# Start-up and tail rescheduling: earlier first projection, table and engine warm-ups, split final residual add

A Trainium2 kernel in raw Bass, reviewed for correctness before it was run.

## The reference

~~~python
import jax, jax.numpy as jnp
from jax import lax
import numpy as np
D_MODEL = 2048
BATCH = 1
SEQ = 256
DEPTH = 1
CHUNK = 64
Q_BLOCK = 128
ROPE_THETA = 500000.0
ROPE_FRACTION = 4
NORM_EPS = 1e-6
ATTN_HEAD_DIM = 128
ATTN_WIDTH = D_MODEL // 2
ATTN_HEADS = ATTN_WIDTH // ATTN_HEAD_DIM
ATTN_KV_HEADS = max(1, ATTN_HEADS // 4)
KV_WIDTH = ATTN_KV_HEADS * ATTN_HEAD_DIM
IDX_HEADS = 8
IDX_HEAD_DIM = 64
TOPK_MAX = 256
RWKV_HEAD_DIM = 64
RWKV_WIDTH = D_MODEL - ATTN_WIDTH
RWKV_HEADS = RWKV_WIDTH // RWKV_HEAD_DIM
DECAY_LORA = 64
ICLR_LORA = 64
GATE_LORA = 64
GN_EPS = 64e-5
MIX_WIDTH = ATTN_WIDTH + RWKV_WIDTH
D_FF = 5632
PROJ_SPLITS = (ATTN_WIDTH, KV_WIDTH, KV_WIDTH,
               IDX_HEADS * IDX_HEAD_DIM, IDX_HEAD_DIM, IDX_HEADS,
               RWKV_WIDTH, RWKV_WIDTH, RWKV_WIDTH,
               DECAY_LORA, ICLR_LORA, GATE_LORA)
PROJ_WIDTH = sum(PROJ_SPLITS)
kernel_name = 'hymba_dsa_rwkv7_macaron_block'
def rms_norm(x, g):
    x32 = x.astype(jnp.float32)
    y = x32 * lax.rsqrt(jnp.mean(x32 * x32, axis=-1, keepdims=True) + NORM_EPS)
    return (y * g.astype(jnp.float32)).astype(x.dtype)
def swiglu(x, w_gate, w_up, w_down):
    return (jax.nn.silu(x @ w_gate) * (x @ w_up)) @ w_down
def rope_partial(x, pos):
    dh = x.shape[-1]
    rot = dh // ROPE_FRACTION
    half = rot // 2
    inv_freq = ROPE_THETA ** (-(jnp.arange(half, dtype=jnp.float32) * 2.0 / rot))
    ang = pos.astype(jnp.float32)[:, None] * inv_freq[None, :]
    cos = jnp.cos(ang)[None, :, None, :]
    sin = jnp.sin(ang)[None, :, None, :]
    x32 = x.astype(jnp.float32)
    x1, x2, rest = x32[..., :half], x32[..., half:rot], x32[..., rot:]
    out = jnp.concatenate([x1 * cos - x2 * sin, x2 * cos + x1 * sin, rest], axis=-1)
    return out.astype(x.dtype)
def split_columns(u):
    idx = [int(v) for v in np.cumsum(PROJ_SPLITS)[:-1]]
    return jnp.split(u, idx, axis=-1)
def dsa_attention(q, k, v, qi, ki, wi):
    B, S = q.shape[0], q.shape[1]
    G, R, Dh = ATTN_KV_HEADS, ATTN_HEADS // ATTN_KV_HEADS, ATTN_HEAD_DIM
    k_sel = min(TOPK_MAX, S // 4)
    nblk = S // Q_BLOCK
    key_chunk = jnp.arange(S) // CHUNK
    idx_scale = (IDX_HEADS ** -0.5) * (IDX_HEAD_DIM ** -0.5)
    att_scale = Dh ** -0.5
    ki32 = ki.astype(jnp.float32)
    def to_blocks(a):
        return jnp.moveaxis(a.reshape((B, nblk, Q_BLOCK) + a.shape[2:]), 1, 0)
    qb = to_blocks(q.reshape(B, S, G, R, Dh))
    qib = to_blocks(qi)
    wib = to_blocks(wi)
    tb = jnp.arange(S).reshape(nblk, Q_BLOCK)
    def block(args):
        q_blk, qi_blk, wi_blk, t_blk = args
        s_idx = jnp.einsum('bqhd,bsd->bqhs', qi_blk.astype(jnp.float32), ki32)
        score = jnp.einsum('bqh,bqhs->bqs', wi_blk.astype(jnp.float32) * idx_scale,
                           jax.nn.relu(s_idx))
        q_chunk = t_blk // CHUNK
        admissible = key_chunk[None, :] <= q_chunk[:, None]
        score = jnp.where(admissible[None], score, -jnp.inf)
        _, sel = lax.top_k(score, k_sel)
        valid = (sel // CHUNK) <= q_chunk[None, :, None]
        k_g = jax.vmap(lambda kb, ib: kb[ib])(k, sel)
        v_g = jax.vmap(lambda vb, ib: vb[ib])(v, sel)
        s = jnp.einsum('bqgrd,bqngd->bqgrn', q_blk.astype(jnp.float32),
                       k_g.astype(jnp.float32)) * att_scale
        s = jnp.where(valid[:, :, None, None, :], s, -jnp.inf)
        p = jax.nn.softmax(s, axis=-1)
        o = jnp.einsum('bqgrn,bqngd->bqgrd', p, v_g.astype(jnp.float32))
        return o.astype(q.dtype)
    out = lax.map(block, (qb, qib, wib, tb))
    return jnp.moveaxis(out, 0, 1).reshape(B, S, ATTN_WIDTH)
def token_shift_lerp(p, mu):
    prev = jnp.pad(p, ((0, 0), (1, 0), (0, 0)))[:, :-1]
    return p + (prev - p) * mu
def rwkv7_time_mix(r_p, k_p, v_p, wd_p, ad_p, gd_p, mu_r, mu_k, mu_v, mu_w, mu_a, mu_g,
                   w0, w2, a0, a2, g2, k_k, k_a, r_k, gn_gain, gn_bias):
    B, S = r_p.shape[0], r_p.shape[1]
    H, N = RWKV_HEADS, RWKV_HEAD_DIM
    dt = r_p.dtype
    r = token_shift_lerp(r_p, mu_r)
    k = token_shift_lerp(k_p, mu_k)
    v = token_shift_lerp(v_p, mu_v)
    xw = token_shift_lerp(wd_p, mu_w)
    xa = token_shift_lerp(ad_p, mu_a)
    xg = token_shift_lerp(gd_p, mu_g)
    w = -jax.nn.softplus(-(w0 + jnp.tanh(xw) @ w2)) - 0.5
    decay = jnp.exp(-jnp.exp(w.astype(jnp.float32)))
    a = jax.nn.sigmoid((a0 + xa @ a2).astype(jnp.float32))
    g = jax.nn.sigmoid(xg) @ g2
    hd = lambda t: t.reshape(B, S, H, N).astype(jnp.float32)
    r, k, v, a, decay = hd(r), hd(k), hd(v), hd(a), hd(decay)
    kk = k * k_k.reshape(H, N).astype(jnp.float32)
    kk = kk / jnp.maximum(jnp.sqrt(jnp.sum(kk * kk, axis=-1, keepdims=True)), 1e-12)
    k = k * (1.0 + (a - 1.0) * k_a.reshape(H, N).astype(jnp.float32))
    def step(state, xs):
        r_t, w_t, k_t, v_t, a_t, b_t = xs
        sa = jnp.einsum('bhvk,bhk->bhv', state, a_t)
        state = (state * w_t[:, :, None, :] + sa[..., None] * b_t[:, :, None, :]
                 + v_t[..., None] * k_t[:, :, None, :])
        y_t = jnp.einsum('bhvk,bhk->bhv', state, r_t)
        return state, y_t
    tf = lambda t: jnp.moveaxis(t, 1, 0)
    state0 = jnp.zeros((B, H, N, N), jnp.float32)
    _, y = lax.scan(step, state0, (tf(r), tf(decay), tf(k), tf(v), tf(-kk), tf(kk * a)))
    y = jnp.moveaxis(y, 0, 1)
    mean = jnp.mean(y, axis=-1, keepdims=True)
    var = jnp.mean(jnp.square(y - mean), axis=-1, keepdims=True)
    y = ((y - mean) * lax.rsqrt(var + GN_EPS)).reshape(B, S, RWKV_WIDTH)
    y = y * gn_gain.astype(jnp.float32) + gn_bias.astype(jnp.float32)
    bonus = jnp.sum(r * k * r_k.astype(jnp.float32), axis=-1, keepdims=True) * v
    y = y + bonus.reshape(B, S, RWKV_WIDTH)
    return (y * g.astype(jnp.float32)).astype(dt)
def setup_inputs(seed: int = 0) -> dict:
    key = jax.random.key(seed)
    ks = iter(jax.random.split(key, 40))
    L, D, F = DEPTH, D_MODEL, D_FF
    nrm = lambda shape, scale: jax.random.normal(next(ks), shape, jnp.float32) * scale
    gain = lambda shape: 1.0 + nrm(shape, 0.02)
    unif = lambda shape, lo, hi: jax.random.uniform(next(ks), shape, jnp.float32, lo, hi)
    return {
        'x': nrm((BATCH, SEQ, D), 1.0),
        'ffn1_norm': gain((L, D)),
        'ffn1_w_gate': nrm((L, D, F), D ** -0.5),
        'ffn1_w_up': nrm((L, D, F), D ** -0.5),
        'ffn1_w_down': nrm((L, F, D), F ** -0.5),
        'mix_norm': gain((L, D)),
        'w_in': nrm((L, D, PROJ_WIDTH), D ** -0.5),
        'w_out': nrm((L, MIX_WIDTH, D), MIX_WIDTH ** -0.5),
        'rwkv_mu_r': unif((L, RWKV_WIDTH), 0.0, 1.0),
        'rwkv_mu_k': unif((L, RWKV_WIDTH), 0.0, 1.0),
        'rwkv_mu_v': unif((L, RWKV_WIDTH), 0.0, 1.0),
        'rwkv_mu_w': unif((L, DECAY_LORA), 0.0, 1.0),
        'rwkv_mu_a': unif((L, ICLR_LORA), 0.0, 1.0),
        'rwkv_mu_g': unif((L, GATE_LORA), 0.0, 1.0),
        'rwkv_w0': unif((L, RWKV_WIDTH), -6.5, -1.5),
        'rwkv_w2': nrm((L, DECAY_LORA, RWKV_WIDTH), 0.1 * DECAY_LORA ** -0.5),
        'rwkv_a0': nrm((L, RWKV_WIDTH), 0.1),
        'rwkv_a2': nrm((L, ICLR_LORA, RWKV_WIDTH), 0.1 * ICLR_LORA ** -0.5),
        'rwkv_g2': nrm((L, GATE_LORA, RWKV_WIDTH), GATE_LORA ** -0.5),
        'rwkv_k_k': 0.85 + nrm((L, RWKV_WIDTH), 0.02),
        'rwkv_k_a': gain((L, RWKV_WIDTH)),
        'rwkv_r_k': nrm((L, RWKV_HEADS, RWKV_HEAD_DIM), 0.1),
        'rwkv_gn_gain': gain((L, RWKV_WIDTH)),
        'rwkv_gn_bias': nrm((L, RWKV_WIDTH), 0.02),
        'ffn2_norm': gain((L, D)),
        'ffn2_w_gate': nrm((L, D, F), D ** -0.5),
        'ffn2_w_up': nrm((L, D, F), D ** -0.5),
        'ffn2_w_down': nrm((L, F, D), F ** -0.5),
        'final_norm': gain((D,)),
    }
def reference(x, ffn1_norm, ffn1_w_gate, ffn1_w_up, ffn1_w_down, mix_norm, w_in, w_out,
              rwkv_mu_r, rwkv_mu_k, rwkv_mu_v, rwkv_mu_w, rwkv_mu_a, rwkv_mu_g,
              rwkv_w0, rwkv_w2, rwkv_a0, rwkv_a2, rwkv_g2, rwkv_k_k, rwkv_k_a, rwkv_r_k,
              rwkv_gn_gain, rwkv_gn_bias, ffn2_norm, ffn2_w_gate, ffn2_w_up, ffn2_w_down,
              final_norm):
    B, S, _ = x.shape
    pos = jnp.arange(S)
    h = x
    for l in range(DEPTH):
        h = h + 0.5 * swiglu(rms_norm(h, ffn1_norm[l]), ffn1_w_gate[l], ffn1_w_up[l], ffn1_w_down[l])
        u = rms_norm(h, mix_norm[l]) @ w_in[l]
        q, k, v, qi, ki, wi, rr, rk, rv, wd, ad, gd = split_columns(u)
        q = rope_partial(q.reshape(B, S, ATTN_HEADS, ATTN_HEAD_DIM), pos)
        k = rope_partial(k.reshape(B, S, ATTN_KV_HEADS, ATTN_HEAD_DIM), pos)
        v = v.reshape(B, S, ATTN_KV_HEADS, ATTN_HEAD_DIM)
        qi = rope_partial(qi.reshape(B, S, IDX_HEADS, IDX_HEAD_DIM), pos)
        ki = rope_partial(ki.reshape(B, S, 1, IDX_HEAD_DIM), pos)[:, :, 0]
        attn_out = dsa_attention(q, k, v, qi, ki, wi)
        rwkv_out = rwkv7_time_mix(rr, rk, rv, wd, ad, gd,
                                  rwkv_mu_r[l], rwkv_mu_k[l], rwkv_mu_v[l],
                                  rwkv_mu_w[l], rwkv_mu_a[l], rwkv_mu_g[l],
                                  rwkv_w0[l], rwkv_w2[l], rwkv_a0[l], rwkv_a2[l], rwkv_g2[l],
                                  rwkv_k_k[l], rwkv_k_a[l], rwkv_r_k[l],
                                  rwkv_gn_gain[l], rwkv_gn_bias[l])
        h = h + jnp.concatenate([attn_out, rwkv_out], axis=-1) @ w_out[l]
        h = h + 0.5 * swiglu(rms_norm(h, ffn2_norm[l]), ffn2_w_gate[l], ffn2_w_up[l], ffn2_w_down[l])
    return rms_norm(h, final_norm)
_drawn_inputs = setup_inputs
def setup_inputs(seed=0):
    import zlib
    import numpy as np
    out = dict(_drawn_inputs(seed))
    spreads = {}
    factors = {'ffn1_norm': 3.605,
     'rwkv_mu_w': 30.126,
     'rwkv_mu_a': 8.0,
     'rwkv_w2': 8.0,
     'rwkv_a0': 3.741,
     'rwkv_a2': 3.377,
     'rwkv_k_k': 35.358,
     'rwkv_k_a': 7.746,
     'rwkv_gn_gain': 30.077,
     'rwkv_gn_bias': 31.214,
     'ffn2_norm': 7.645,
     'final_norm': 7.469}
    for name, (base, spread) in spreads.items():
        noise = np.random.default_rng([zlib.crc32(name.encode()), seed]).standard_normal(out[name].shape)
        drawn = base * np.exp(spread * noise) if base else spread * noise
        out[name] = __import__('jax').numpy.asarray(drawn.astype(out[name].dtype))
    for name, factor in factors.items():
        out[name] = (out[name] * factor).astype(out[name].dtype)
    return out
~~~

## The kernel before

This version passed the check below.

Parts that the change does not touch are left out, as marked.

~~~python
from contextlib import ExitStack
import numpy as np
import concourse.bass as bass
from concourse import mybir
F32 = mybir.dt.float32
F32R = mybir.dt.float32r
ALU = mybir.AluOpType
ACT = mybir.ActivationFunctionType
AX = mybir.AxisListType
P = 128
D = 2048
S = 256
TB = S // P
F = 5632
COLS = 512
KD = D // P
KF = F // P
NORM_EPS = 1e-6
AW = 1024
RW = 1024
NT = RW // P
SLOTS = 4
KT = 2
GD = KD // KT
GF = KF // KT
FC = F // COLS
DC = D // COLS
MIX_GROUPS = 11 * GD + DC * GD
AH = 8
KVW = 256
ATT_SCALE = float(P) ** -0.5
IDX_HEADS = 8
IDX_SCALE = (IDX_HEADS ** -0.5) * (64 ** -0.5)
TOPK = 64
TAKEN = -float(2.0 ** 127)
HIDDEN = -float(2.0 ** 126)
OFF = -1e30
RH = 16
C = 64
NCHUNK = S // C
GN_EPS = 64e-5
DECAY = float(np.exp(-0.5))
CONST_WIDTH = 2816
def constants():
# ... lines 45 to 67 left out
    t[:, 1280:1792] = np.tile(t[0:32, 1280:1792], (4, 1))
# ... lines 69 to 72 left out
def build(nc, a, out):
    with ExitStack() as ctx:
        address = {}
        def sb(name, shape, dt=F32):
            handle = ctx.enter_context(nc.sbuf_tensor(name, shape, dt))
            address[name] = nc.sbuf_base - 4 * int(np.prod(shape[1:]))
            return handle
        def pb(name, shape):
            return ctx.enter_context(nc.psum_tensor(name, shape, F32))
        def sem(name):
            return ctx.enter_context(nc.semaphore(name))
        UNIT = NT * S * 4
# ... lines 85 to 115 left out
        KB = 1024
# ... lines 117 to 181 left out
        widx_scale = sb("widx_scale", [P, TB])
        att_scale = sb("att_scale", [P, TB])
        widx = sb("widx", [P, TB, IDX_HEADS])
        ka1 = sb("ka1", [P, NT])
        mu1 = sb("mu1", [P, 3 * NT])
        pend = sb("pend", [P, NT * NCHUNK, 1])
        x_dram = nc.dram_tensor("x_dram", [DC, P, TB, COLS], F32, kind="Internal").ap()
        quads_dram = nc.dram_tensor("quads_dram", [4, 32, 4, 256], F32, kind="Internal").ap()
        n_dram = nc.dram_tensor("n_dram", [4, 2 * RH, 32, 32], F32, kind="Internal").ap()
        t_dram = nc.dram_tensor("t_dram", [2, 4, 2 * RH, 32, 32], F32, kind="Internal").ap()
        psA = pb("psA", [P, TB, COLS])
        psB = pb("psB", [P, TB, COLS])
        psT = pb("psT", [P, 2 * COLS])
        psM = pb("psM", [P, 2 * COLS])
        pA, pB = (ps[:, :, :].rearrange("p b c -> p (b c)") for ps in (psA, psB))
        pT, pM = psT[:, :], psM[:, :]
        PER = 2 * GD
        m0 = FC * PER + DC * GF
        raw_landed = [sem(f"raw_landed{i}") for i in range(SLOTS)]
        hi_ready = sem("hi_ready")
        lo_ready = sem("lo_ready")
        group_used = sem("group_used")
        const_landed = sem("const_landed")
        tables_landed = sem("tables_landed")
        params_turned = sem("params_turned")
        params_ready = sem("params_ready")
        x_landed = [sem(f"x_landed{c}") for c in range(DC)]
        square_ready = sem("square_ready")
        norm_step = sem("norm_step")
        root_ready = sem("root_ready")
        first_landed = sem("first_landed")
        gained = sem("gained")
        rows_ready = sem("rows_ready")
        xs_turned = sem("xs_turned")
        xh_ready = sem("xh_ready")
        xl_ready = sem("xl_ready")
        silu_ready = sem("silu_ready")
        act_ready = sem("act_ready")
        quads_ready = sem("quads_ready")
        quads_stored = sem("quads_stored")
        quads_landed = sem("quads_landed")
        hh_ready = sem("hh_ready")
        hl_ready = sem("hl_ready")
        x_added = sem("x_added")
# ... lines 226 to 244 left out
        def load_group(sp, src, base, n, per, j, ncol=COLS):
            g = base + j
            slot = g % SLOTS
            if not (isinstance(n, int) and g + n * per < SLOTS):
                sp.wait_ge(hi_ready, n * per + g - SLOTS + 1)
                sp.wait_ge(lo_ready, n * per + g - SLOTS + 1)
            sp.dma_start(raw[:, slot, :, 0:ncol], src).then_inc(raw_landed[slot], 16)
        def split_hi(base, n, per, j, ncol=COLS):
            g = base + j
            slot = g % SLOTS
            extra = 16 * min(max(g // SLOTS + 1 - m0 // SLOTS, 0), GD // SLOTS)
            nc.scalar.wait_ge(raw_landed[slot], n * (16 * per // SLOTS) + 16 * (g // SLOTS + 1) + extra)
            if not (isinstance(n, int) and g + n * per < SLOTS):
                nc.scalar.wait_ge(group_used, n * per + g - SLOTS + 1)
            nc.scalar.copy(whi[:, slot, :, 0:ncol], raw[:, slot, :, 0:ncol]).then_inc(hi_ready, 1)
        def split_lo(base, n, per, j, ncol=COLS):
            g = base + j
            slot = g % SLOTS
            nc.vector.wait_ge(hi_ready, n * per + g + 1)
            if not (isinstance(n, int) and g + n * per < SLOTS):
                nc.vector.wait_ge(group_used, n * per + g - SLOTS + 1)
            nc.vector.tensor_tensor(wlo[:, slot, :, 0:ncol], raw[:, slot, :, 0:ncol],
                                    whi[:, slot, :, 0:ncol].bitcast(F32), ALU.subtract).then_inc(lo_ready, 1)
        def wait_group(base, n, per, j):
            nc.tensor.wait_ge(lo_ready, n * per + base + j + 1)
        def project_tokens(ps, h, l, base, n, per, j, k0, first, last, ncol=COLS):
            wait_group(base, n, per, j)
            slot = (base + j) % SLOTS
            for t in range(KT):
                for tb in range(TB):
                    tok = slice(tb * P, tb * P + P)
                    for p, (lhs, rhs) in enumerate(((h, whi), (h, wlo), (l, whi))):
                        mm = nc.tensor.matmul(ps[:, tb, 0:ncol], lhs[:, k0 + t, tok], rhs[:, slot, t, 0:ncol],
                                              start=(first and t == 0 and p == 0),
                                              stop=(last and t == KT - 1 and p == 2))
            mm.then_inc(group_used, 1)
        def rows(w, k0):
            return w[k0 * P:(k0 + KT) * P, :].rearrange("(t p) n -> p t n", p=P)
        def squares_act(f, c):
            if f == 0:
                nc.scalar.wait_ge(x_landed[c], 16)
            else:
                nc.scalar.wait_ge(x_added, DC * (f - 1) + c + 1)
            for tb in range(TB):
                nc.scalar.activation(silu[:, tb, :], x[:, tb, c * COLS:(c + 1) * COLS], ACT.Square,
                                     accum_out=squares[:, tb, c:c + 1]).then_inc(square_ready, 1)
                nc.scalar.wait_ge(square_ready, TB * (DC * f + c) + tb + 1)
        HALF = D // 2
        def root_act(f):
            nc.scalar.wait_ge(norm_step, 3 * f + 2)
            nc.scalar.activation(ss[:, f, 0:2], ss[:, f, 0:2], ACT.Sqrt).then_inc(root_ready, 1)
        def mean_dve(f):
            nc.vector.wait_ge(square_ready, TB * DC * (f + 1))
            nc.vector.tensor_reduce(ss[:, f, 0:2], squares[:, :, :], AX.X, ALU.add).then_inc(norm_step, 1)
            nc.vector.wait_ge(norm_step, 3 * f + 1)
            nc.vector.tensor_scalar(ss[:, f, 0:2], ss[:, f, 0:2], 1.0 / D, NORM_EPS, ALU.mult, ALU.add)\
                .then_inc(norm_step, 1)
        def inverse_dve(f):
            nc.vector.wait_ge(root_ready, f + 1)
            nc.vector.reciprocal(rstd[:, f, :], ss[:, f, 0:2]).then_inc(norm_step, 1)
        def rstd_ready(eng, f):
            eng.wait_ge(norm_step, 3 * f + 3)
        QK = 4
        def turned_in(f, c):
            if f == 0 and c >= 2:
                return (psB[:, :, :].rearrange("p b c -> p (b c)"), psT)[c - 2]
            return (psT, psM)[c % 2]
        def turn_x(f, c):
            if f == 0:
                nc.tensor.wait_ge(x_landed[c], 16)
            else:
                nc.tensor.wait_ge(x_added, DC * (f - 1) + c + 1)
            if f:
                nc.tensor.wait_ge(xl_ready, DC * f + c - 1)
            elif c == 3:
                nc.tensor.wait_ge(xl_ready, 1)
            if f == 0 and c == 1:
                nc.tensor.wait_ge(params_ready, 1)
            ps = turned_in(f, c)
            for t in range(QK):
                for tb in range(TB):
                    k = c * QK + t
                    mm = nc.tensor.transpose(ps[:, t * S + tb * P:t * S + tb * P + P], x[:, tb, k * P:k * P + P], ident)
            mm.then_inc(xs_turned, 1)
        def x_hi(f, c):
            nc.scalar.wait_ge(xs_turned, DC * f + c + 1)
            if c == 0:
                nc.scalar.wait_ge(params_ready, 1 + (f > 0))
            ps = turned_in(f, c)
            for t in range(QK):
                k = c * QK + t
                g = f * KD + k
                mm = nc.scalar.activation(xh[:, k, :], ps[:, t * S:t * S + S], ACT.Copy, scale=pcol[:, g:g + 1])
            mm.then_inc(xh_ready, 1)
        def x_lo(f, c):
            nc.vector.wait_ge(xh_ready, DC * f + c + 1)
            ps = turned_in(f, c)
            for t in range(QK):
                k = c * QK + t
                g = f * KD + k
                mm = nc.vector.scalar_tensor_tensor(xl[:, k, :], ps[:, t * S:t * S + S], pcol[:, g:g + 1],
                                                    xh[:, k, :].bitcast(F32), ALU.mult, ALU.subtract)
            mm.then_inc(xl_ready, 1)
        def quads_store(sp, f, n):
            sp.wait_ge(quads_ready, n + (f * FC + 1))
            for q in range(4):
                sp.dma_start(quads_dram.rearrange("q i a r -> a i q r")[q], quads_out[32 * q:32 * q + 32])\
                    .then_inc(quads_stored, 16)
        def quads_load(sp, f, n):
            sp.wait_ge(quads_stored, n * 64 + 64 * (f * FC + 1))
            sp.dma_start(quads_in, quads_dram.rearrange("q i a r -> (q i) a r")).then_inc(quads_landed, 16)
        def turned_tokens(arr, n, tb):
            return arr[:, bass.ds(n * 4, 4), tb * P:tb * P + P].rearrange("p m (a j) -> p m a j", a=4)
        def ffn_load(sp, f, base, w_gate, w_up, w_down):
            def chunk(n):
                col = n * COLS
                for j in range(SLOTS if f == 0 and isinstance(n, int) else 0, GD):
                    load_group(sp, rows(w_gate, j * KT)[:, :, bass.ds(col, COLS)], base, n, PER, j)
                    if j == 6 and not (isinstance(n, int) and n == 0):
                        quads_store(sp, f, n - 1)
                for j in range(GD):
                    if j == 2 and not (isinstance(n, int) and n == 0):
                        quads_load(sp, f, n - 1)
                    load_group(sp, rows(w_up, j * KT)[:, :, bass.ds(col, COLS)], base, n, PER, GD + j)
            chunk(0)
            if f == 1:
# ... lines 371 to 374 left out
            down = base + FC * PER
            def down_half(m, first):
                for j in range(2 * GF):
                    if first and j == 6:
                        quads_store(sp, f, FC - 1)
                    if first and j == 10:
                        quads_load(sp, f, FC - 1)
                    col = (2 * m + j // GF) * COLS
                    load_group(sp, rows(w_down, (j % GF) * KT)[:, :, bass.ds(col, COLS)], down, m, 2 * GF, j)
            down_half(0, True)
            with sp.Fori(1, DC // 2) as m:
                down_half(m, False)
        def ffn_act(f, base, first_act):
            def silu_gate(n):
                nc.scalar.wait_ge(group_used, n * PER + (base + GD))
                if not (isinstance(n, int) and n == 0 and f == 0):
                    nc.scalar.wait_ge(act_ready, n + f * FC)
                if isinstance(n, int) and n == 0:
                    rstd_ready(nc.scalar, 2 * f)
                for tb in range(TB):
                    last = nc.scalar.activation(silu[:, tb, :], psA[:, tb, :], ACT.Silu, scale=rstd[:, 2 * f, tb:tb + 1])
                last.then_inc(silu_ready, 1)
            def turned_hi(n):
# ... lines 398 to 400 left out
                last.then_inc(hh_ready, 1)
            def chunk(n, first):
                for j in range(PER):
                    if not (first and j < SLOTS):
                        split_hi(base, n, PER, j)
                    if first:
                        first_act(j)
                    if j == GD + SLOTS - 1:
                        if not first:
                            nc.scalar.wait_ge(quads_stored, n * 64 + 64 * f * FC)
                        silu_gate(n)
                    if j == GD + SLOTS and not first:
                        turned_hi(n - 1)
            chunk(0, True)
# ... lines 415 to 428 left out
        def ffn_dve(f, base, first_dve):
            def gate_up(n):
                nc.vector.wait_ge(silu_ready, n + (f * FC + 1))
                nc.vector.wait_ge(group_used, n * PER + (base + PER))
                if not (isinstance(n, int) and n == 0 and f == 0):
                    nc.vector.wait_ge(hl_ready, n + f * FC)
# ... lines 435 to 443 left out
            def turned_lo(n):
# ... lines 445 to 448 left out
                last.then_inc(hl_ready, 1)
            def chunk(n, first):
                for j in range(PER):
                    if not (first and j < SLOTS):
                        split_lo(base, n, PER, j)
                    if j == SLOTS - 1 and not first:
                        gate_up(n - 1)
                        turn_quads(n - 1)
                    if first:
                        first_dve(j)
                    elif j == GD + SLOTS + 1:
                        turned_lo(n - 1)
            chunk(0, True)
# ... lines 462 to 465 left out
            for j in range(SLOTS):
                split_lo(down, 0, 2 * GF, j)
            gate_up(FC - 1)
            turn_quads(FC - 1)
            for c in range(DC):
                for j in range(GF):
                    if c or j >= SLOTS:
                        split_lo(down, 0, 0, c * GF + j)
                    if not c and j == GD + SLOTS + 1:
                        turned_lo(FC - 1)
                    if c and j == SLOTS - 1:
                        add_down(f, down, c - 1)
                    if f == 0 and c and j == 3 * SLOTS + 1:
                        x_lo(1, c - 1)
                    if f == 1 and c and j == 3 * SLOTS - 1:
                        gain_dve(c - 1)
        def add_down(f, down, c):
            nc.vector.wait_ge(group_used, down + (c + 1) * GF)
            ps = (psA, psB)[c % 2]
            nc.vector.scalar_tensor_tensor(x[:, :, c * COLS:(c + 1) * COLS], ps[:, :, :], 0.5,
                                           x[:, :, c * COLS:(c + 1) * COLS], ALU.mult, ALU.add)\
                .then_inc(x_added, 1)
        def gain_dve(c):
# ... lines 489 to 492 left out
            tt(x[:, :, cols_], x[:, :, cols_], fgain[:, cols_].unsqueeze(1).to_broadcast([P, TB, COLS]), ALU.mult)\
                .then_inc(gained, 1)
        def turn_params():
            nc.tensor.wait_ge(const_landed, 16 * (6 + len(_CHANNELS)))
            nc.tensor.transpose(psM[:, 0:P], prow[:, :], ident)
            nc.tensor.transpose(psM[:, P:P + 2], prow2[:, :], ident[0:2, 0:2]).then_inc(params_turned, 1)
        def params_dve():
            nc.vector.wait_ge(params_turned, 2)
            nc.vector.tensor_copy(pcol2[:, :], psM[:, P:P + 2])
            nc.vector.tensor_copy(pcol[:, KD:P], psM[:, KD:P]).then_inc(params_ready, 1)
        def ffn_pe(f, base):
            def chunk(n, first):
                if not first:
                    nc.tensor.wait_ge(silu_ready, n + f * FC)
                for j in range(GD):
                    if first and j % 2 == 0:
                        if f == 0:
                            if j == 0:
                                turn_x(0, 0)
                                turn_x(0, 1)
                                turn_x(0, 2)
                        elif j == 2:
                            turn_x(2, 3)
                        nc.tensor.wait_ge(xl_ready, 4 * (2 * f) + j // 2 + 1)
                    project_tokens(psA, xh, xl, base, n, PER, j, j * KT, j == 0, j == GD - 1)
                    if first and f == 0 and j == 1:
                        turn_x(0, 3)
                if not first:
                    nc.tensor.wait_ge(act_ready, n + f * FC)
                elif f == 0:
                    turn_params()
                for j in range(GD):
                    project_tokens(psB, xh, xl, base, n, PER, GD + j, j * KT, j == 0, j == GD - 1)
            chunk(0, True)
            chunk(1, False)
            with nc.tensor.Fori(2, FC) as n:
                chunk(n, False)
            down = base + FC * PER
            nc.tensor.wait_ge(silu_ready, (f + 1) * FC)
            nc.tensor.wait_ge(hl_ready, (f + 1) * FC - 1)
            for c in range(DC):
                if c == 1:
                    nc.tensor.wait_ge(act_ready, (f + 1) * FC)
                if c >= 2:
                    nc.tensor.wait_ge(x_added, added_before_down[f] + c - 1)
                for j in range(GF):
                    if f == 0 and c and j == 2 * SLOTS:
                        turn_x(1, c - 1)
                    if c == 0 and j == (KF - 4) // KT:
                        nc.tensor.wait_ge(hl_ready, (f + 1) * FC)
                    project_tokens((psA, psB)[c % 2], hh, hl, down, 0, 0, c * GF + j, j * KT,
                                   j == 0, j == GF - 1)
        FFN_GROUPS = FC * PER + DC * GF
        ki_col, wi_col, rkv_col = 2048, 2112, 2120
        lora_col = rkv_col + 3 * RW
        KI, WI, LORA = 0, 64, 72
        SMALL = LORA + 192
        NCH = 11
# ... lines 551 to 553 left out
        KV_COL = 8
# ... lines 555 to 559 left out
        def load_small(sp):
            sp.dma_start(consts[:, P:], a["consts"][:, P:]).then_inc(tables_landed, 16)
            for j in range(GD):
# ... lines 563 to 566 left out
                for at, lo, hi in ((KI, ki_col, rkv_col), (LORA, lora_col, lora_col + 192)):
                    sp.dma_start(raw[:, slot, :, at:at + hi - lo], in_rows(j * KT, lo, hi))\
                        .then_inc(raw_landed[slot], 16)
            sp.wait_ge(x_added, DC)
            sp.dma_start(lora_w[0:64, :], a["rwkv_w2"]).then_inc(lora_landed, 16)
            sp.dma_start(lora_w[64:P, :], a["rwkv_a2"]).then_inc(lora_landed, 16)
        def load_in(sp, g0, g1):
            for g in range(g0, g1):
                c, j = g // GD, g % GD
                load_group(sp, in_rows(j * KT, in_col[c], in_col[c] + COLS), m0 + c * GD, 0, 0, j)
        def load_out(sp, g0, g1):
            for g in range(g0, g1):
                c, part, j = out_order[g]
                load_group(sp, rows(a["w_out"], (4 * part + j) * KT)[:, :, c * COLS:(c + 1) * COLS], w0_out, 0, 0, g)
        def spill_x(sp):
            for c in range(DC):
# ... lines 583 to 599 left out
        def mix_pool(pool):
# ... lines 601 to 605 left out
            pool.memset(tinv[:, 0:1024:33], 1.0).then_inc(t_one, 1)
        def project_channels(ps, cts, base, n, per, j, k0, first, last):
            slot = (base + j) % SLOTS
            for i, ct in enumerate(cts):
# ... lines 610 to 614 left out
            return mm
        def project_small_tokens(ps, at, step, col, width, base, j, k0, first, last):
            slot = (base + j) % SLOTS
            for t in range(KT):
# ... lines 619 to 626 left out
        def win_small():
            for j in range(GD):
                if j % 2 == 0:
                    if j == 2:
                        turn_x(1, 3)
                    nc.tensor.wait_ge(xl_ready, 4 + j // 2 + 1)
                project_tokens(psA, xh, xl, m0, 0, 0, j, j * KT, j == 0, j == GD - 1, SMALL)
        def spread_scale():
# ... lines 635 to 651 left out
        def win_groups(g0, g1):
            for g in range(g0, g1):
                c, j = g // GD, g % GD
                base = m0 + c * GD
                if c >= 2 and j == 0:
                    nc.tensor.wait_ge(in_read, c - 1)
                wait_group(base, 0, 0, j)
                if c == KV_COL:
                    project_small_tokens(pA, 2 * S, S, 2 * P, 2 * P, base, j, j * KT, j == 0, j == GD - 1)
                    mm = project_channels(pA, (0, 1), base, 0, 0, j, j * KT, j == 0, j == GD - 1)
                else:
                    mm = project_channels((pA, pB)[c % 2], range(4), base, 0, 0, j, j * KT,
                                          j == 0, j == GD - 1)
                mm.then_inc(group_used, 1)
        def turned(ps, i):
            return ps[32 * i:32 * i + 32, :].rearrange("p (a j) -> p j a", j=32)
        def tiles(ps):
            return ps[:, :].rearrange("p (t s) -> p t s", s=S)
        def small_out():
            nc.scalar.wait_ge(group_used, m0 + GD)
            rstd_ready(nc.scalar, 1)
            nc.scalar.wait_ge(rows_ready, 1)
# ... lines 674 to 684 left out
        def in_out(c):
            ps = (pA, pB)[c % 2]
            nc.vector.wait_ge(group_used, m0 + (c + 1) * GD)
            if c == 1:
                stored(nc.vector, "scale", 0)
            half = 4 * ((c - 1) % 2)
            scaled((k, v, r)[(c - 1) // 2][:, half:half + 4, :], tiles(ps)).then_inc(in_read, 1)
        def keys_out():
            nc.vector.wait_ge(group_used, m0 + (KV_COL + 1) * GD)
            vdone(scaled(kr[:, :, :], tiles((pA, pB)[KV_COL % 2])[:, 0:2, :]), "kr_out")
        def values_out():
            ps = (pA, pB)[KV_COL % 2]
            A.wait_ge(group_used, m0 + (KV_COL + 1) * GD)
            A.wait_ge(in_read, KV_COL)
            for tb in range(TB):
# ... lines 700 to 703 left out
        def index_out():
            A.wait_ge(group_used, m0 + 8 * GD)
            A.wait_ge(in_read, 7)
            full(A, "bonus", 1)
            A.copy(qi[:, 0:4, :], tiles(pB)).then_inc(in_read, 1)
        def q_out(c):
            half = c - KV_COL - 1
            ps = (pA, pB)[c % 2]
            A.wait_ge(group_used, m0 + (c + 1) * GD)
            A.wait_ge(in_read, c)
            if half == 0:
# ... lines 715 to 726 left out
        PAIRS = (pA, pB, pT, pM)
        T_, M_ = 2, 3
# ... lines 729 to 743 left out
        def fill(name, i):
            if before[name, i]:
                nc.tensor.wait_ge(round_read[pair[name, i]], before[name, i])
            return PAIRS[pair[name, i]]
        def filled(mm):
# ... lines 749 to 782 left out
        V, A, T = nc.vector, nc.scalar, nc.tensor
# ... lines 784 to 806 left out
        HALVES = [16 + i for i in range(16)] + list(range(16))
# ... lines 808 to 966 left out
        def substitute(q0, q1):
# ... lines 968 to 972 left out
            for i in range(q0, q1):
# ... lines 974 to 979 left out
                V.wait_ge(multiplied, i + 1)
                tt(tv[:, i + 1:32, 0:i + 1], tv[:, i + 1:32, 0:i + 1], tmp, ALU.add).then_inc(substituted, 1)
        def scan_sa(c):
            half, blk = c % 2, c // 2
# ... lines 984 to 1204 left out
        def win_act():
            def splits(g0, g1):
                for g in range(g0, g1):
                    split_hi(m0, 0, 0, g, SMALL if g < GD else COLS)
            def A_scale():
                ps = full(A, "scale", 0)
                aread(A.copy(token_scale[:, :], ps[:, 0:S]), "scale", 0)
            def sigmoids(name, dst, bias, i):
                ps = full(A, name, i)
# ... lines 1214 to 1217 left out
            def kk_scaled(out, t0, t1, func):
                for t in range(t0, t1):
                    last = A.activation(out[:, t, :], k[:, t, :], func, scale=col("k_k", t))
                return last
            splits(GD, GD + SLOTS)
            A_scale()
            small_out()
            splits(GD + SLOTS, 14)
            small_act()
            splits(14, 16)
            need(A, "lora_wa")
            adone(A.activation(lora_wa[0:64, 0, :], lora_wa[0:64, 0, :], ACT.Tanh), "tanh")
            need(A, "lora_g")
            adone(A.activation(lora_gs[0:64, 0, :], lora_gs[0:64, 0, :], ACT.Sigmoid), "gsig")
            splits(16, 18)
            sigmoids("z", sw, "w0", 0)
            sigmoids("za", iclr, "a0", 0)
            splits(18, 20)
            sigmoids("z", sw, "w0", 1)
            sigmoids("za", iclr, "a0", 1)
            splits(20, 21)
            shift_act(1)
            splits(21, 23)
            need(A, "lsum")
            adone(A.activation(pdec[:, :, :], lsum[:, :, :], ACT.Exp, scale=-DECAY), "p")
            splits(23, 24)
            adone(A.activation(pinv[:, :, :], lsum[:, :, :], ACT.Exp, scale=DECAY), "pinv")
            splits(24, 25)
            need(A, "k0")
            kk_scaled(ksq, 0, 4, ACT.Square)
            splits(25, 28)
            shift_act(2)
            kk_scaled(kk, 0, 4, ACT.Copy)
            splits(28, 29)
            need(A, "k1")
            adone(kk_scaled(ksq, 4, 8, ACT.Square), "kk_sq")
            adone(kk_scaled(kk, 4, 8, ACT.Copy), "kk_raw")
            splits(29, 33)
            stored(A, "kn", 0)
            adone(A.activation(hstat[:, 1, :], hstat[:, 0, :], ACT.Sqrt), "kk_root")
            splits(33, 39)
            shift_act(3)
            splits(39, 40)
            A.wait_ge(x_stored, 16 * DC)
# ... lines 1262 to 1781 left out
        def out_dve():
            def add(c):
                V.wait_ge(group_used, w0_out + (14, 16, 24, 32)[c])
                V.wait_ge(x_back, 16 * DC)
                xc = x[:, :, c * COLS:(c + 1) * COLS]
                tt(xc, (psA, psB)[c % 2][:, :, :], xc, ALU.add).then_inc(x_added, 1)
            for g in range(15, DC * GD):
                split_lo(w0_out, 0, 0, g)
# ... lines 1790 to 1813 left out
        def mix_dve():
            for j in range(SLOTS - 1):
                split_lo(m0, 0, 0, j, SMALL)
            add_down(0, FC * PER, DC - 1)
            split_lo(m0, 0, 0, SLOTS - 1, SMALL)
            split_lo(m0, 0, 0, SLOTS, SMALL)
            x_lo(1, 3)
            for j in range(SLOTS + 1, GD):
                split_lo(m0, 0, 0, j, SMALL)
            mean_dve(1)
            split_lo(m0, 0, 0, GD)
            inverse_dve(1)
            rstd_ready(V, 1)
            V.scalar_tensor_tensor(widx_scale[:, :], rstd[:, 1, :], IDX_SCALE, rstd[:, 1, :], ALU.mult, ALU.mult)\
                .then_inc(rows_ready, 1)
            V.tensor_scalar(att_scale[:, :], rstd[:, 1, :], ATT_SCALE, None, ALU.mult).then_inc(rows_ready, 1)
            V.tensor_copy(rows_of[:, :, :], rstd[:, 1, :].unsqueeze(2).to_broadcast([P, TB, P])).then_inc(rows_ready, 1)
            win_dve()
# ... lines 1832 to 1836 left out
        ffn1, ffn2 = a["ffn1"], a["ffn2"]
        base2 = FFN_GROUPS + MIX_GROUPS
        block = ctx.enter_context(nc.Block())
        @block.sync
        def _(sp):
            xv = a["x"].rearrange("(b p) d -> p b d", p=P)
            for c in range(DC):
                sp.dma_start(x[:, :, c * COLS:(c + 1) * COLS], xv[:, :, c * COLS:(c + 1) * COLS])\
                    .then_inc(x_landed[c], 16)
                load_group(sp, rows(ffn1[0], c * KT)[:, :, 0:COLS], 0, 0, PER, c)
            ffn_load(sp, 0, 0, *ffn1)
            mix_load_all(sp)
            ffn_load(sp, 1, base2, *ffn2)
            ov = out.rearrange("(b p) d -> p b d", p=P)
            for c in (0, 1, 2, 3):
# ... lines 1852 to 1858 left out
                pool.dma_start(prow[n:n + KD, :], a[name].rearrange("(k p) -> k p", p=P)).then_inc(const_landed, 16)
                n += KD
            for name in _CHANNELS:
                pool.dma_start(prow[n:n + NT, :], a[name].rearrange("(k p) -> k p", p=P)).then_inc(const_landed, 16)
                n += NT
            for row, col_, name in ((0, 0, "rwkv_mu_w"), (0, 64, "rwkv_mu_a"), (1, 0, "rwkv_mu_g"), (1, 64, "rwkv_mu_g")):
                pool.dma_start(prow2[row:row + 1, col_:col_ + 64], a[name].rearrange("(o n) -> o n", o=1))\
                    .then_inc(const_landed, 16)
            mix_pool(pool)
        @block.scalar
        def _(act):
            act.dma_start(consts[:, 0:P], a["consts"][:, 0:P]).then_inc(first_landed, 16)
            act.dma_start(prow[0:KD, :], a["ffn1_norm"].rearrange("(k p) -> k p", p=P)).then_inc(first_landed, 16)
            def squares_first(j):
                if SLOTS <= j < GD:
                    squares_act(0, j - SLOTS)
                if j == GD + 2:
                    root_act(0)
            x_hi(0, 0)
            split_hi(0, 0, PER, 0)
            x_hi(0, 1)
            split_hi(0, 0, PER, 1)
            split_hi(0, 0, PER, 2)
            x_hi(0, 2)
            split_hi(0, 0, PER, 3)
            x_hi(0, 3)
            ffn_act(0, 0, squares_first)
            mix_act()
            for j in range(SLOTS):
                split_hi(base2, 0, PER, j)
                if j == 1:
                    x_hi(2, 2)
            def squares_last(j):
                if j == SLOTS + 1:
                    x_hi(2, 3)
                if j == GD - 1:
                    squares_act(2, 3)
                if j == GD + 1:
                    root_act(2)
            ffn_act(1, base2, squares_last)
            squares_act(3, 3)
            root_act(3)
            rstd_ready(act, 3)
            for c in (1, 3):
                act.wait_ge(gained, c + 1)
                for tb in range(TB):
                    xc = x[:, tb, c * COLS:(c + 1) * COLS]
                    last = nc.scalar.activation(xc, xc, ACT.Copy, scale=rstd[:, 3, tb:tb + 1])
                last.then_inc(scaled_act, 1)
        @block.vector
        def _(dve):
            dve.wait_ge(params_turned, 1)
            nc.vector.tensor_copy(pcol[:, 0:KD], psM[:, 0:KD]).then_inc(params_ready, 1)
            x_lo(0, 0)
            split_lo(0, 0, PER, 0)
            x_lo(0, 1)
            split_lo(0, 0, PER, 1)
            split_lo(0, 0, PER, 2)
            x_lo(0, 2)
            split_lo(0, 0, PER, 3)
            x_lo(0, 3)
            def mean_first(j):
                if j == GD + 1:
                    mean_dve(0)
                if j == GD + 3:
                    inverse_dve(0)
                    rstd_ready(dve, 0)
                    params_dve()
            ffn_dve(0, 0, mean_first)
            mix_dve()
            def mean_second(j):
                if j == SLOTS + 1:
                    x_lo(2, 3)
                if j == GD:
                    mean_dve(2)
                if j == GD + 2:
                    inverse_dve(2)
                    rstd_ready(dve, 2)
            ffn_dve(1, base2, mean_second)
            add_down(1, base2 + FC * PER, DC - 1)
            mean_dve(3)
            gain_dve(DC - 1)
            inverse_dve(3)
            rstd_ready(dve, 3)
            dve.wait_ge(gained, DC)
            for c in (0, 2):
                for tb in range(TB):
                    xc = x[:, tb, c * COLS:(c + 1) * COLS]
                    last = nc.vector.tensor_scalar(xc, xc, rstd[:, 3, tb:tb + 1], None, ALU.mult)
                last.then_inc(scaled_dve, 1)
        @block.tensor
        def _(pe):
            pe.wait_ge(first_landed, 32)
            nc.tensor.transpose(psM[:, 0:KD], prow[0:KD, :], ident[0:KD, 0:KD]).then_inc(params_turned, 1)
            ffn_pe(0, 0)
            mix_pe()
            ffn_pe(1, base2)
_CHANNELS = ["rwkv_mu_r", "rwkv_mu_k", "rwkv_mu_v", "rwkv_w0", "rwkv_a0", "rwkv_k_k", "rwkv_k_a", "rwkv_r_k",
             "rwkv_gn_gain", "rwkv_gn_bias"]
def launch(nc, args, out):
    a = {}
    for name, v in args.items():
        a[name] = v if name == "final_norm" else v[0]
    a["rwkv_r_k"] = a["rwkv_r_k"].rearrange("h n -> (h n)")
    for f in ("ffn1", "ffn2"):
        a[f] = (a[f + "_w_gate"], a[f + "_w_up"], a[f + "_w_down"])
    a["consts"] = nc.inline_tensor(constants(), "constants").ap()
    build(nc, a, out[0])
def kernel(**inputs):
    import numpy as _np
    import concourse.bacc as _bacc
    from concourse import mybir as _mybir
# ... lines 1971 to 1973 left out
    for name, v in inputs.items():
        v = _np.ascontiguousarray(v)
        arrays[f"in_{name}"] = v
        args[name] = nc.dram_tensor(f"in_{name}", v.shape, _mybir.dt.from_np(v.dtype), kind="ExternalInput").ap()
    out = nc.dram_tensor("out", (1, S, D), F32, kind="ExternalOutput").ap()
# ... lines 1979 to 1982 left out
~~~

## The change

The change shortens the serial stretches at the two ends of the block. At the start, weight splits go ahead of activation splits, the first activation chunk passes from ScalarE to VectorE tile by tile, and TensorE starts its first projection once two k-tiles are ready. A small Copy and an otherwise unused Sqrt do ScalarE set-up work off the critical path. At the end, the last residual add is done per token block so that squaring can start on the first half, and in the mixer one weight split moves ahead of a pair of Exp calls.

~~~diff
--- before.py
+++ after.py
@@ -203,8 +203,12 @@
         group_used = sem("group_used")
         const_landed = sem("const_landed")
         tables_landed = sem("tables_landed")
         params_turned = sem("params_turned")
+        warm_ready = sem("warm_ready")
+        first_hi = sem("first_hi")
+        first_lo = sem("first_lo")
+        half_added = sem("half_added")
         params_ready = sem("params_ready")
         x_landed = [sem(f"x_landed{c}") for c in range(DC)]
         square_ready = sem("square_ready")
         norm_step = sem("norm_step")
@@ -282,11 +286,13 @@
             return w[k0 * P:(k0 + KT) * P, :].rearrange("(t p) n -> p t n", p=P)
         def squares_act(f, c):
             if f == 0:
                 nc.scalar.wait_ge(x_landed[c], 16)
-            else:
+            elif (f, c) != (3, DC - 1):
                 nc.scalar.wait_ge(x_added, DC * (f - 1) + c + 1)
             for tb in range(TB):
+                if (f, c) == (3, DC - 1):
+                    nc.scalar.wait_ge(half_added, tb + 1)
                 nc.scalar.activation(silu[:, tb, :], x[:, tb, c * COLS:(c + 1) * COLS], ACT.Square,
                                      accum_out=squares[:, tb, c:c + 1]).then_inc(square_ready, 1)
                 nc.scalar.wait_ge(square_ready, TB * (DC * f + c) + tb + 1)
         HALF = D // 2
@@ -334,17 +340,27 @@
             for t in range(QK):
                 k = c * QK + t
                 g = f * KD + k
                 mm = nc.scalar.activation(xh[:, k, :], ps[:, t * S:t * S + S], ACT.Copy, scale=pcol[:, g:g + 1])
+                if f == 0 and c == 0 and t < QK - 1:
+                    mm.then_inc(first_hi, 1)
             mm.then_inc(xh_ready, 1)
         def x_lo(f, c):
-            nc.vector.wait_ge(xh_ready, DC * f + c + 1)
+            first = f == 0 and c == 0
+            if not first:
+                nc.vector.wait_ge(xh_ready, DC * f + c + 1)
             ps = turned_in(f, c)
             for t in range(QK):
+                if first and t < QK - 1:
+                    nc.vector.wait_ge(first_hi, t + 1)
+                elif first:
+                    nc.vector.wait_ge(xh_ready, 1)
                 k = c * QK + t
                 g = f * KD + k
                 mm = nc.vector.scalar_tensor_tensor(xl[:, k, :], ps[:, t * S:t * S + S], pcol[:, g:g + 1],
                                                     xh[:, k, :].bitcast(F32), ALU.mult, ALU.subtract)
+                if first and t == KT - 1:
+                    mm.then_inc(first_lo, 1)
             mm.then_inc(xl_ready, 1)
         def quads_store(sp, f, n):
             sp.wait_ge(quads_ready, n + (f * FC + 1))
             for q in range(4):
@@ -507,16 +523,19 @@
                 for j in range(GD):
                     if first and j % 2 == 0:
                         if f == 0:
                             if j == 0:
-                                turn_x(0, 0)
                                 turn_x(0, 1)
-                                turn_x(0, 2)
+                                nc.tensor.wait_ge(first_lo, 1)
                         elif j == 2:
                             turn_x(2, 3)
-                        nc.tensor.wait_ge(xl_ready, 4 * (2 * f) + j // 2 + 1)
+                        if f or j:
+                            nc.tensor.wait_ge(xl_ready, 4 * (2 * f) + j // 2 + 1)
+                    if first and f == 0 and j == 1:
+                        turn_x(0, 2)
+                        nc.tensor.wait_ge(xl_ready, 1)
                     project_tokens(psA, xh, xl, base, n, PER, j, j * KT, j == 0, j == GD - 1)
-                    if first and f == 0 and j == 1:
+                    if first and f == 0 and j == 2:
                         turn_x(0, 3)
                 if not first:
                     nc.tensor.wait_ge(act_ready, n + f * FC)
                 elif f == 0:
@@ -1236,12 +1255,11 @@
             sigmoids("z", sw, "w0", 1)
             sigmoids("za", iclr, "a0", 1)
             splits(20, 21)
             shift_act(1)
-            splits(21, 23)
+            splits(21, 24)
             need(A, "lsum")
             adone(A.activation(pdec[:, :, :], lsum[:, :, :], ACT.Exp, scale=-DECAY), "p")
-            splits(23, 24)
             adone(A.activation(pinv[:, :, :], lsum[:, :, :], ACT.Exp, scale=DECAY), "pinv")
             splits(24, 25)
             need(A, "k0")
             kk_scaled(ksq, 0, 4, ACT.Square)
@@ -1873,12 +1891,14 @@
                 if SLOTS <= j < GD:
                     squares_act(0, j - SLOTS)
                 if j == GD + 2:
                     root_act(0)
+            act.wait_ge(warm_ready, 1)
+            nc.scalar.activation(pend[:, 0, :], pend[:, 1, :], ACT.Copy, scale=pend[:, 2, :])
+            split_hi(0, 0, PER, 0)
             x_hi(0, 0)
-            split_hi(0, 0, PER, 0)
+            split_hi(0, 0, PER, 1)
             x_hi(0, 1)
-            split_hi(0, 0, PER, 1)
             split_hi(0, 0, PER, 2)
             x_hi(0, 2)
             split_hi(0, 0, PER, 3)
             x_hi(0, 3)
@@ -1895,8 +1915,9 @@
                     squares_act(2, 3)
                 if j == GD + 1:
                     root_act(2)
             ffn_act(1, base2, squares_last)
+            nc.scalar.activation(att_scale[:, :], att_scale[:, :], ACT.Sqrt)
             squares_act(3, 3)
             root_act(3)
             rstd_ready(act, 3)
             for c in (1, 3):
@@ -1906,14 +1927,15 @@
                     last = nc.scalar.activation(xc, xc, ACT.Copy, scale=rstd[:, 3, tb:tb + 1])
                 last.then_inc(scaled_act, 1)
         @block.vector
         def _(dve):
+            nc.vector.memset(pend[:, :, :], 1.0).then_inc(warm_ready, 1)
             dve.wait_ge(params_turned, 1)
             nc.vector.tensor_copy(pcol[:, 0:KD], psM[:, 0:KD]).then_inc(params_ready, 1)
+            split_lo(0, 0, PER, 0)
             x_lo(0, 0)
-            split_lo(0, 0, PER, 0)
+            split_lo(0, 0, PER, 1)
             x_lo(0, 1)
-            split_lo(0, 0, PER, 1)
             split_lo(0, 0, PER, 2)
             x_lo(0, 2)
             split_lo(0, 0, PER, 3)
             x_lo(0, 3)
@@ -1934,9 +1956,12 @@
                 if j == GD + 2:
                     inverse_dve(2)
                     rstd_ready(dve, 2)
             ffn_dve(1, base2, mean_second)
-            add_down(1, base2 + FC * PER, DC - 1)
+            nc.vector.wait_ge(group_used, base2 + FC * PER + DC * GF)
+            for tb in range(TB):
+                xc = x[:, tb, (DC - 1) * COLS:DC * COLS]
+                nc.vector.scalar_tensor_tensor(xc, psB[:, tb, :], 0.5, xc, ALU.mult, ALU.add).then_inc(half_added, 1)
             mean_dve(3)
             gain_dve(DC - 1)
             inverse_dve(3)
             rstd_ready(dve, 3)
@@ -1948,8 +1973,9 @@
                 last.then_inc(scaled_dve, 1)
         @block.tensor
         def _(pe):
             pe.wait_ge(first_landed, 32)
+            turn_x(0, 0)
             nc.tensor.transpose(psM[:, 0:KD], prow[0:KD, :], ident[0:KD, 0:KD]).then_inc(params_turned, 1)
             ffn_pe(0, 0)
             mix_pe()
             ffn_pe(1, base2)
~~~

## The check

The check is the build for the chip, then a run in the instruction-level simulator with its race detector on. The run must end, and the outputs must be finite and agree with the reference within bounds. The ways it can end:

A. it passes
B. a data race: two accesses to the same memory (SBUF, PSUM or DRAM) that nothing orders, a PSUM bank conflict among them
C. a semaphore race: a wait that different increments can meet, or an increment or clear that is not ordered with a wait and can change what the wait sees
D. deadlock or hang: instructions wait on each other for ever, whether the build finds the cycle, the simulator stops, or the run times out
E. NaN or inf turns up in an output or on the way
F. wrong values: finite, but they differ from the reference by more than the check allows
G. a read of memory that was never written or still holds another tile's data, or an access out of bounds
H. the build refuses the kernel: no space, an operand or instruction that the hardware rules do not allow, or a check of the builder such as low-precision accumulation
I. the chip stops the program with an error

## The review, before the run

**First chunk, ScalarE to VectorE.** `x_hi(0,0)` increments `first_hi` for t=0,1,2 and `xh_ready` for t=3. `x_lo(0,0)` waits for `first_hi` 1, 2, 3 and then `xh_ready` 1, so each `xh[:, k]` is written before it is read.

`first_lo` rises after t = KT-1 = 1. Group 0 reads only k = 0 and 1, so `wait_ge(first_lo, 1)` covers both `xl` and, through VectorE's waits, `xh`. Group 1 reads k = 2 and 3 behind `wait_ge(xl_ready, 1)`. Groups 2, 4 and 6 keep their waits for `xl_ready` 2, 3 and 4.

**PSUM at the start; the place that deserves the least trust.** A `psT` tile is 256 fp32 columns, so t=0 and t=1 share one 2 KiB bank, and t=2 and t=3 share the next. VectorE reads tile 0 once `first_hi` is 1, while ScalarE goes straight on to tile 1 in the same bank. The old `xh_ready` wait kept these reads apart.

Both accesses are reads of unchanging data, so the values are right. The Trainium skill's page "PSUM — Partial Sum Buffer" nevertheless counts two engines reading one bank and quadrant at once as a collision on silicon. No line orders the pair. The check fails here if its detector applies the bank rule to two reads, and passes if a conflict needs a write.

**Other PSUM reuse.**
- `turn_x(0,0)` now precedes the parameter transpose but goes to `psT`; the transpose goes to `psM`.
- `turn_x(0,1)` overwrites `psM` only after `params_ready` 1.
- `turn_x(0,2)` uses `psB`. The up projection starts there after `xl_ready` 4.
- `turn_x(0,3)` reuses `psT` after `xl_ready` 1, when all of `x_lo(0,0)` is done.
- `ident` is covered by `first_landed` 32, which still comes first.

**Start-up deadlock.**
- ScalarE runs split 0, x0, split 1, x1, split 2, x2, split 3, x3. VectorE follows the same order.
- TensorE issues turns 0 and 1 before group 0, turn 2 before group 1, and turn 3 after group 2.
- Group 2 needs `lo_ready` 3, which needs x1 (turn 1). Group 3 needs `lo_ready` 4, which needs x2 (turn 2).
- Group 4 needs split 4, which follows x3 (turn 3, already issued). No cycle appears.

**Warm-up.** The `memset` writes all of `pend` before `warm_ready` lets ScalarE read columns 1 and 2 and write column 0. Later ScalarE increments, which VectorE awaits, order that write before the mixer's use of `pend`. The operands are [P,1], and a pointer scale with Copy is already used in `x_hi`.

**Sqrt on `att_scale`.** The buffer was filled by `mix_dve` with positive values. Its mixer use precedes the second FFN, whose waits order it. No visible code reads it afterwards.

**Tail.**
- `group_used` waits for base2 + FC·PER + DC·GF, the same total as `add_down` for c=3, and `psB` is the right tile for odd c.
- Each `half_added` step covers exactly the token block that is squared next.
- `x_added` now ends at 11 instead of 12. The visible wait for 12, in `squares_act(3,3)`, was replaced. TensorE's second-FFN waits depend only on earlier adds.
- The omitted lines of `gain_dve` could hold another such wait. Since it overwrites `x` after squaring, `square_ready` is the natural gate. `mean_dve(3)` still needs 32 squares, and gets them.

**`splits(21, 24)`.** Split 23 needs group 19 consumed and its raw slot reloaded, which needs `lo_ready` for group 19. A cycle would need VectorE or TensorE to wait for `"p"` before group 19. Split 22 already required group 18 ahead of `"p"`, so this is unlikely, though `win_dve` is not shown.

**Semaphores and numerics.** Each new semaphore has one incrementing engine and monotonic waits. The arithmetic and operand values are unchanged.

Chances: A 0.55, B 0.32, C 0.02, D 0.06, E 0.01, F 0.01, G 0.01, H 0.01, I 0.01.

Forecast: A.

## The result

The version failed with a data race.

~~~text
PsumBankConflict: PSUM bank conflict (core 0): DVE READ(psT) and the earlier Activation READ(psT) both use PSUM bank 4, partitions 0-31, and nothing orders them: the earlier instruction is Activation instruction #6 and engine DVE is only synchronized with Activation instructions through #5. Two engines may not access one 2048-byte PSUM bank within the same 32-partition quadrant at the same time, reads included and whether or not their bytes overlap (here partitions 0-127 on Activation and 0-127 on DVE): the bank is one single-ported RAM per partition and the hardware does not arbitrate. On trn2 the NEFF runs to completion and NRT reports TRAINIUM_NC_ERROR_TYPE_PSUM_COLLISION (NRT_EXEC_COMPLETED_WITH_ERR, code 1004), a colliding read can return corrupted data and a colliding Activation or DVE write is mostly dropped; measured for every pairing of a PE write, an Activation read or write and a DVE read or write in one block, clean across quadrants and across banks. Order the two with a semaphore wait, or put them on different banks. (neuron-cc's scheduler fences such pairs, in a pass concourse does not run; Tile serializes the accesses to each PSUM bank.)
Prior Instruction I-1469 : ACT Activation out=[dt.float32r@xh_set+256:[[4096, 128], [1, 256]]] in=[dt.float32@psT_set+256:[[1024, 128], [1, 256]], 0, dt.float32@pcol_set+1:[[128, 128], [1, 1]], 0] func=ActivationFunctionType.Copy  update:S[first_hi]++1
Current Instruction I-3341 : DVE TensorScalarPtr wait:S[first_hi]>=1 out=[dt.float32r@xl_set:[[4096, 128], [1, 256]]] in=[dt.float32@psT_set:[[1024, 128], [1, 256]], dt.float32@pcol_set:[[128, 128], [1, 1]], dt.float32@xh_set:[[4096, 128], [1, 256]]] op0=AluOpType.mult reverse0=False op1=AluOpType.subtract reverse1=False apply_transpose=False is_tensor_scalar_addr=False is_scalar_tensor_tensor=True is_tensor_tensor_scan=False negate_second_output=False 
~~~

## The repair

A later version passed the same check. Against the failing version:

~~~diff
--- before.py
+++ after.py
@@ -335,30 +335,30 @@
         def x_hi(f, c):
             nc.scalar.wait_ge(xs_turned, DC * f + c + 1)
             if c == 0:
                 nc.scalar.wait_ge(params_ready, 1 + (f > 0))
             ps = turned_in(f, c)
             for t in range(QK):
                 k = c * QK + t
                 g = f * KD + k
                 mm = nc.scalar.activation(xh[:, k, :], ps[:, t * S:t * S + S], ACT.Copy, scale=pcol[:, g:g + 1])
-                if f == 0 and c == 0 and t < QK - 1:
+                if f == 0 and c == 0 and t == KT - 1:
                     mm.then_inc(first_hi, 1)
             mm.then_inc(xh_ready, 1)
         def x_lo(f, c):
             first = f == 0 and c == 0
             if not first:
                 nc.vector.wait_ge(xh_ready, DC * f + c + 1)
             ps = turned_in(f, c)
             for t in range(QK):
-                if first and t < QK - 1:
-                    nc.vector.wait_ge(first_hi, t + 1)
-                elif first:
+                if first and t == 0:
+                    nc.vector.wait_ge(first_hi, 1)
+                elif first and t == KT:
                     nc.vector.wait_ge(xh_ready, 1)
                 k = c * QK + t
                 g = f * KD + k
                 mm = nc.vector.scalar_tensor_tensor(xl[:, k, :], ps[:, t * S:t * S + S], pcol[:, g:g + 1],
                                                     xh[:, k, :].bitcast(F32), ALU.mult, ALU.subtract)
                 if first and t == KT - 1:
                     mm.then_inc(first_lo, 1)
             mm.then_inc(xl_ready, 1)
         def quads_store(sp, f, n):
~~~

## Which parts matter

Each of these was run through the same check:

- only the part of the repair at lines 344 to 344 (from `if f == 0 and c == 0 and t < QK - 1:`) of the failing version: deadlocked ("DeadlockException: Deadlock detected! / simulate(): machine quiescent with 26 timeline(s) still parked — deadlock: /   core 0 I-139: parked on SemWait { wait: SyncWait { sync_type: semaphore, id: 105, ant_name: Some("lo_ready"), wait_mode: sem_ge_imm, wait_value: Some(2), wait_reg: None }, receive_overhead_ns: 0 }")
- only the part of the repair at lines 353 to 355 (from `if first and t < QK - 1:`) of the failing version: failed with a data race, as before

## Why

**The fault.** `psT` holds 2·COLS = 1024 fp32 columns, which is two 2 KiB banks. Each `t` in `x_hi(0, 0)` and `x_lo(0, 0)` reads `S` = 256 columns. So t = 0 and 1 lie in the first bank, and t = 2 and 3 in the second. The tool calls the first one bank 4.

The old `x_lo` waited once for `xh_ready`, which rises on ScalarE's last tile. VectorE therefore began only after ScalarE had finished with both banks.

The change makes ScalarE raise `first_hi` after each of t = 0, 1, 2, and makes VectorE wait for `first_hi` t + 1. Order of events:

1. ScalarE finishes t = 0, and `first_hi` becomes 1.
2. VectorE's t = 0 may start and read `psT` columns 0 to 255.
3. ScalarE goes on to t = 1 and reads columns 256 to 511 of the same bank. Nothing on either side holds one back for the other.

The message shows this pair. The Activation reads `psT_set+256` and writes `xh_set+256`, which is t = 1. The DVE instruction waits `S[first_hi]>=1` and reads `psT_set` from its start, which is t = 0. That wait covers Activation only through instruction #5, and the conflicting read is #6. By the same count VectorE's t = 2 (`first_hi` 3) is unordered with ScalarE's t = 3 in the second bank; the message does not print that pair.

**The repair.** ScalarE now raises `first_hi` once, at `t == KT - 1`, that is t = 1, after its last read of the first bank. VectorE waits for it once before t = 0, and for `xh_ready` before `t == KT`, after ScalarE's last read of the second bank. VectorE can still read one bank while ScalarE reads the other, which is allowed. This is a real ordering, not a silenced check: in this hand-over ScalarE's and VectorE's reads of one `psT` bank can no longer overlap.

**What the part runs decide.** Both hunks are needed.

- With only the `x_lo` lines, `first_hi` still reaches 1 after t = 0. VectorE's wait before t = 0 is met too early, and the race remains.
- With only the `x_hi` line, `first_hi` ends at 1, while the unchanged `x_lo` asks for 2 at t = 1. On VectorE, `x_lo(0, 0)` stands before `split_lo(0, 0, PER, 1)`, whose increment would take `lo_ready` to 2. VectorE stops inside `x_lo`, so `lo_ready` stays at 1. The printed wait for `lo_ready` 2 fits SyncE's `load_group` at g = 5 (5 − 4 + 1), which stands after the load for g = 4. TensorE's `wait_group` for j = 1 also asks for 2, but it stands after `wait_ge(first_lo, 1)`, and `first_lo` is never raised. This is not a cycle: VectorE's wait for `first_hi` 2 has no increment to meet it.

Keeping the three increments and letting VectorE wait for `first_hi` 2 before t = 0 should also order the first bank, with the repaired `xh_ready` wait for the second (not run).

The warm-up Copy and Sqrt, the moved splits and transposes, `first_lo`, `splits(21, 24)` and the halved tail add have nothing to do with the failure. The passing version keeps them all.

The evidence does not settle whether the two reads coincide in time, or what the colliding elements would hold.

## On a chip

It can do harm on a chip. The Trainium skill's page "PSUM — Partial Sum Buffer" reports a ScalarE read against a VectorE read of one bank and quadrant, disjoint columns included, as raising `PSUM_COLLISION` (status 1004), with colliding reads mostly returning wrong data. That would spoil parts of `xh` or `xl`; no chip run of this kernel is shown, so how often the two reads would overlap is open.

## The review in hindsight

The review found the exact pair: VectorE on tile 0 after `first_hi` 1, ScalarE on tile 1 in the same bank, with "No line orders the pair". It named this the place of least trust and then forecast a pass, with 0.55 for A against 0.32 for B.

The step that went wrong is "The check fails here if its detector applies the bank rule to two reads, and passes if a conflict needs a write." It treated that question as open and leaned to the harmless answer, having noted that "the values are right". The page it cited, "PSUM — Partial Sum Buffer", says that reads against reads collide, so unchanging data is no defence under the bank rule. An unordered pair on one bank, found by arithmetic, should have carried the forecast.

The code gave the same sign: the old `xh_ready` wait ahead of t = 0 kept these reads apart, as the review itself noted, and the change moved it to t = 3.

Its checks of the start-up order, the warm-up and the tail held: the repaired version keeps those parts and passes.

## What to carry to other kernels

When a hand-over between two engines is made finer, count PSUM banks per step. If several steps share one 2 KiB bank and quadrant, and nothing holds the first engine back between them, check that the second engine's first access to it waits for the first engine's last access to it, not for the first step alone. Two reads of unchanging data still conflict when two engines touch one bank and quadrant with nothing between them. When increments are thinned out, change the waits with them: in one of the part runs here, a wait for 2 against a single increment hung the kernel.
